# A change to a kernel

A Trainium2 kernel in raw Bass. Each change is traced through the code before it is run; then its result is given, and at the end why.

## The inputs

From the reference program:

~~~python
D_MODEL = 2048
BATCH = 1
SEQ = 128
DEPTH = 2
DEC_BATCH = 1
DEC_SEQ = 128
PAST_LEN = 128
GRID_W = 64
N_MIXERS = 2
NA_HEADS = 16
NA_HEAD_DIM = D_MODEL // NA_HEADS
NA_WIN_ROWS = 8
NA_WIN_COLS = 16
GLA_HEADS = 4
GLA_KEY_DIM = D_MODEL // 2
GLA_VAL_DIM = D_MODEL
GLA_DK = GLA_KEY_DIM // GLA_HEADS
GLA_DV = GLA_VAL_DIM // GLA_HEADS
GLA_GATE_RANK = 16
GLA_GATE_NORM = 16.0
GLA_CHUNK = 64
D_FF = 4 * D_MODEL
ROPE_THETA = 10000.0
EPS = 1e-6
ATTN_Q_BLOCK = 128
N_NA_LAYERS = (DEPTH + 1) // 2
N_GLA_LAYERS = DEPTH // 2
NEG_INF = -1e30
kernel_name = 'hybrid_natten_gla_diffusion_step'
_drawn_inputs = setup_inputs
def setup_inputs(seed: int = 0) -> dict:
    key = jax.random.key(seed)
    ks = jax.random.split(key, 24)
    nrm = lambda k, shape, s: jax.random.normal(k, shape, jnp.float32) * s
    d = D_MODEL
    return {
        'x_prompt': nrm(ks[0], (BATCH, SEQ, d), 1.0),
        'x_sample': nrm(ks[1], (DEC_BATCH, DEC_SEQ, d), 1.0),
        'cache_na_k': nrm(ks[2], (DEC_BATCH, N_NA_LAYERS, NA_HEADS, PAST_LEN, NA_HEAD_DIM), 1.0),
        'cache_na_v': nrm(ks[3], (DEC_BATCH, N_NA_LAYERS, NA_HEADS, PAST_LEN, NA_HEAD_DIM), 1.0),
        'state_gla': nrm(ks[4], (DEC_BATCH, N_GLA_LAYERS, 2, GLA_HEADS, GLA_DK, GLA_DV), 1.0),
        'c': nrm(ks[5], (DEC_BATCH, d), 1.0),
        'c_ctx': nrm(ks[6], (d,), 1.0),
        'w_ada': nrm(ks[7], (DEPTH, d, 6 * d), 0.5 * d ** -0.5),
        'b_ada': nrm(ks[8], (DEPTH, 6 * d), 0.01),
        'norm_g': 1.0 + nrm(ks[9], (DEPTH, 4, d), 0.01),
        'w_qkv_na': nrm(ks[10], (N_NA_LAYERS, d, 3 * d), d ** -0.5),
        'w_o_na': nrm(ks[11], (N_NA_LAYERS, d, d), d ** -0.5),
        'rpb_na': nrm(ks[12], (N_NA_LAYERS, NA_HEADS, 2 * NA_WIN_ROWS - 1, 2 * NA_WIN_COLS - 1), 0.1),
        'w_qkvg_gla': nrm(ks[13], (N_GLA_LAYERS, d, 2 * GLA_KEY_DIM + 2 * GLA_VAL_DIM), d ** -0.5),
        'w_a1_gla': nrm(ks[14], (N_GLA_LAYERS, 2, d, GLA_GATE_RANK), d ** -0.5),
        'w_a2_gla': nrm(ks[15], (N_GLA_LAYERS, 2, GLA_GATE_RANK, GLA_KEY_DIM), GLA_GATE_RANK ** -0.5),
        'b_a_gla': nrm(ks[16], (N_GLA_LAYERS, 2, GLA_KEY_DIM), 0.1),
        'g_head_gla': 1.0 + nrm(ks[17], (N_GLA_LAYERS, GLA_DV), 0.01),
        'w_o_gla': nrm(ks[18], (N_GLA_LAYERS, GLA_VAL_DIM, d), GLA_VAL_DIM ** -0.5),
        'w1_mlp': nrm(ks[19], (DEPTH, d, D_FF), d ** -0.5),
        'w2_mlp': nrm(ks[20], (DEPTH, D_FF, d), D_FF ** -0.5),
    }
def setup_inputs(seed=0):
    import zlib
    import numpy as np
    out = dict(_drawn_inputs(seed))
    spreads = {}
    factors = {'state_gla': 15.741,
     'norm_g': 3.66,
     'rpb_na': 4.019,
     'g_head_gla': 64.0,
     'cache_na_k': 8.0,
     'cache_na_v': 8.0}
    for name, (base, spread) in spreads.items():
        noise = np.random.default_rng([zlib.crc32(name.encode()), seed]).standard_normal(out[name].shape)
        drawn = base * np.exp(spread * noise) if base else spread * noise
        out[name] = __import__('jax').numpy.asarray(drawn.astype(out[name].dtype))
    for name, factor in factors.items():
        out[name] = (out[name] * factor).astype(out[name].dtype)
    return out
~~~

## The kernel

This version passes the check below. Parts that the changes do not touch are left out, as marked.

~~~python
import concourse.bass as bass
from concourse import mybir
from contextlib import ExitStack
import numpy as np
P = 128
D = 2048
KC = D // P
TOK = 128
T2 = 2 * TOK
FF = 4 * D
HID_GROUPS = FF // D
ADA = 6 * D
UNIT_ROWS = 1024
UKC = UNIT_ROWS // P
UC = 256
# ... lines 16 to 23 left out
DK = 256
DV = 512
KEY = GLA_H * DK
CHUNK = 64
# ... lines 28 to 33 left out
ADA_BLOCKS = ADA // P
# ... lines 35 to 47 left out
    after = [s > t, s < t]
# ... lines 49 to 58 left out
def build_program(nc, x_prompt, x_sample, cache_na_k, cache_na_v, state_gla, c, c_ctx, w_ada, b_ada, norm_g,
# ... lines 60 to 70 left out
    with ctx:
# ... lines 72 to 80 left out
        SCR = sb("SCR", [P, 3 * KC * T2])
# ... lines 82 to 84 left out
        X = sb("X", [P, 2, D])
# ... lines 86 to 104 left out
        S4 = KC * T2
        SQ = SCR[:, 0:S4].rearrange("p (c t) -> p c t", c=KC)
        Y = SCR[:, 2 * S4:3 * S4].rearrange("p (s n) -> p s n", s=2)
        YC = 512
        YN = D // YC
        JUNK = SCR[:, S4:S4 + 2 * YC].rearrange("p (b n) -> p b n", b=2)
        DIAG = SCR[:, S4 + 1024:S4 + 1280].rearrange("p (s n) -> p s n", s=2)
# ... lines 112 to 116 left out
        SMALL = SCR[:, S4 + 8 * T2:S4 + 8 * T2 + 4 * P].rearrange("p (a n) -> p a n", a=4)
        CE = SCR[:, S4 + 10 * T2:S4 + 10 * T2 + 32]
        CC = SCR[:, S4 + 11 * T2:S4 + 11 * T2 + 32]
# ... lines 120 to 127 left out
        FC = 512
        FG = FC // P
        FIRST = [x.rearrange("p (c n) -> p c n", c=4) for x in (
            ADW[:, 0, :], ADW[:, 1, :], SCR[:, 2 * S4:2 * S4 + UNIT], SCR[:, 2 * S4 + UNIT:3 * S4])]
# ... lines 132 to 137 left out
        M_MLP0 = M_WO0 + D // UC
        MLP_SLABS = 2 * HID_GROUPS * D // UC
        M_QKV1 = M_MLP0 + MLP_SLABS
        M_WO1 = M_QKV1 + 3 * D // UC
        M_MLP1 = M_WO1 + D // UC
        M_END = M_MLP1 + MLP_SLABS
        NB = D // UC // 2
        A_QKV0 = 2 * D // UC
        A_WO0 = A_QKV0 + M_WO0 - M_REST
        A_MLP0 = 5 * D // UC + 1
        PU = NB + 2
        QU = 4
        GU = PU + QU
        QUADS0, QUADS1 = HID_GROUPS - 1, 2
        SKIP = QUADS0 * QU
        A_QKV1 = A_MLP0 + HID_GROUPS * PU + 1
        A_WO1 = A_QKV1 + 2 * NB
        A_MLP1 = A_WO1 + 3
        A_END = 2 * ADA // UC
        BETWEEN = {0: A_MLP0 - 1, 1: A_QKV1 - 1, 2: A_MLP1 - 1}
        QUAD_UNITS = [A_MLP0 + GU * g + PU for g in range(QUADS0)] + [A_MLP1 + SKIP, A_END - QU]
        assert A_MLP1 + SKIP + 2 * QU - 1 == A_END
# ... lines 160 to 180 left out
        h_ready = sem("h_ready")
# ... lines 182 to 187 left out
        SQUARED = {key: number + 1 for number, key in enumerate(SQUARES)}
        sumsq = sem("sumsq")
        std_ready = sem("std_ready")
        x_ready = sem("x_ready")
# ... lines 192 to 195 left out
        y_zero = sem("y_zero")
# ... lines 197 to 205 left out
        GAINY = [x[:, 0:S4].rearrange("p (b n) -> p b n", b=2) for x in (TMP, TMP, SCR, TMP)]
        XJUNK = [x[:, S4 + 4 * YC:S4 + 6 * YC].rearrange("p (b n) -> p b n", b=2) for x in (TMP, TMP, SCR)]
        YG3 = [x[:, S4 + 6 * YC:S4 + 8 * YC].rearrange("p (b n) -> p b n", b=2) for x in (TMP, TMP, SCR, TMP)]
        YJUNK = [x[:, S4:S4 + 2 * YC].rearrange("p (b n) -> p b n", b=2) for x in (TMP, TMP, SCR, TMP)]
# ... lines 210 to 218 left out
        def out_units(g, n, a):
            return () if a is None else tuple((g * PU + (a + NB + at), g * GU + (a + NB + at)) for at in PLAN_MLP[n])
        mod_rows = nc.dram_tensor("mod_rows", [2 * ADA // UC, 2, 2, 4, P], f32, kind="Internal").ap()
        FLUSHES = [(A_QKV0, 32, A_WO0, 0), (32, 40, 40, 0), (40, 64, 64 - 2 * QU, 2), (64, 80, A_WO1, QUADS0),
                   (80, 88, 88 - SKIP, QUADS0), (88, A_END, A_MLP1, QUADS0 + QUADS1)]
# ... lines 224 to 227 left out
        PICK = [CB[:, 1408 + 32 * b:1440 + 32 * b] for b in range(2)]
        XF = X[:, :, :].rearrange("p b n -> p (b n)")
        QN = QU * UC
        QACC = [XF[:, QN * b:QN * b + QN] for b in range(2)]
        QH = QN
        QTILE = [XF[:, 2 * QN + QH * q:2 * QN + QH * q + QH] for q in range(2 * QN // QH)]
        x_park = nc.dram_tensor("x_park", [P, 2 * D], f32, kind="Internal").ap()
        quad_in = [sem(f"quad_in{q}") for q in range(2 * QN // QH)]
# ... lines 236 to 242 stand in the diff
        x_parked, x_back, pick_ready = sem("x_parked"), sem("x_back"), sem("pick_ready")
        NORM_OF = ((0, 0, 1, 2), (1, 0, 3, 5), (2, 1, 1, 2), (3, 1, 3, 5))
        def rows_stored(a):
            return a * 32 - A_QKV0 * 32
        def gained(f, b, n):
            return YG3[f][:, b, :] if n == YN - 1 else Y[:, b, YC * n:YC * n + YC]
        def norm_number(f, b, pre):
            return 4 * f + 2 * b + 1 + pre if f < 3 else 4 * f + b + 1
        def output_base(m):
            return m + 4 * NB * (HID_GROUPS - 1) + 2 * NB
        def evacuated(m0, n, b):
            return m0 * 2 + (4 + 2 * sum(EVAC_INCS[:n]) + EVAC_INCS[n] * (b + 1))
# ... lines 255 to 260 left out
        HEAD_AT = {h + 2: h for h in range(TAIL)}
        PROBS_AT = {r + 1: h for r, h in HEAD_AT.items()}
        W = 2 * DH
        OQ = SCR[:, 0:S4].rearrange("p (h t) -> p h t", h=NA_H)
        O_HI = HIDF[:, S4:2 * S4].rearrange("p (c t) -> p c t", c=KC)
        O_LO = HIDF[:, 0:S4].rearrange("p (c t) -> p c t", c=KC)
        RING = SCR[:, 2 * S4:3 * S4]
        KR = [RING[:, 512 * j:512 * j + 512].rearrange("p (h t) -> p h t", h=2) for j in range(2)]
        VR = [RING[:, 1024 + 512 * j:1536 + 512 * j].rearrange("p (s n) -> p s n", s=2) for j in range(2)]
        FIRST_V = SCR[:, S4:S4 + 1024 * FV].rearrange("p (v s n) -> p v s n", v=FV, s=2)
# ... lines 271 to 296 left out
        def attention_tensor(pe, unit, feature_body, token_body, ada_rows):
# ... lines 298 to 342 left out
            def between(r):
                h, before = HEAD_AT.get(r), PROBS_AT.get(r)
                def point(q):
                    if q == 0 and before is not None:
                        turn_probs(before)
                    if q == 1:
                        if h is not None:
# ... lines 350 to 355 left out
                    if q == 2:
                        if h is not None:
                            cache_scores(h)
                        if before is not None:
                            outputs(before).then_inc(o_done, 1)
# ... lines 361 to 374 left out
            for r, (kind, j) in enumerate(ORDER):
                for u in range(2):
                    unit(M_REST + r, (M_REST + r) % 2, u, token_body if kind == "V" else feature_body, None, between(r))
# ... lines 378 to 381 left out
        def attention_scalar(act, split_hi, ada_row, store_row):
# ... lines 383 to 411 left out
            for r in range(SLABS):
                m, s = M_REST + r + 1, (M_REST + r + 1) % 2
                h, before = HEAD_AT.get(r), PROBS_AT.get(r)
                if before is not None:
                    turned_probs(before)
                heads = (TAIL, TAIL + 1) if r == LAST else () if h is None else (h,)
# ... lines 418 to 428 left out
                if before is not None and before % 4 == 3:
                    o_hi(before // 4)
# ... lines 431 to 434 left out
        def attention_vector(dve, split_lo, evacuate, halves):
# ... lines 436 to 453 left out
            def o_lo(q):
                dve.wait_ge(sem("o_hi"), q + 1)
                h = slice(4 * q, 4 * q + 4)
                tt(O_LO[:, h, :], OQ[:, h, :], O_HI[:, h, :].bitcast(f32), ALU.subtract).then_inc(h_ready, 1)
            def evacuate_slab(r):
# ... lines 459 to 461 left out
                elif kind == "K":
# ... lines 463 to 466 left out
            for r in range(SLABS):
                m, s = M_REST + r + 1, (M_REST + r + 1) % 2
                h, before = HEAD_AT.get(r), PROBS_AT.get(r)
                if r:
                    evacuate_slab(r - 1)
                    done = PROBS_AT.get(r - 1)
                    if done is not None and done % 4 == 3:
                        o_lo(done // 4)
                split_lo(m, s, UNIT, (0,))
                heads = (TAIL, TAIL + 1) if r == LAST else () if h is None else (h,)
                for x in heads:
                    maxima(x)
                if before is not None:
                    copy_out(before)
# ... lines 481 to 516 left out
        QKB = [SCR[:, 1024 * b:1024 * b + 1024].rearrange("p (x s n) -> p x s n", x=2, s=2) for b in range(2)]
        VG = SCR[:, S4:2 * S4].rearrange("p (s n) -> p s n", s=2)
        GG = SCR[:, 2 * S4:3 * S4].rearrange("p (s n) -> p s n", s=2)
        A1 = SCR[:, 2 * S4:2 * S4 + KC * 64].rearrange("p (c n) -> p c n", c=KC)
        LOWR = SCR[0:64, 2 * S4 + 1024:2 * S4 + 1536].rearrange("p (d n) -> p d n", d=2)
# ... lines 522 to 530 left out
        ROT = [SCR[:, 2048 + P * x:2048 + P * x + P].rearrange("p (h n) -> p h n", h=2) for x in range(2)]
        ATTSUM = [SCR[:, 2304 + P * t:2304 + P * t + P] for t in range(2)]
        FINAL = [SCR[:, 2560 + DV * x:2560 + DV * x + DV] for x in range(2)]
        QST = SCR[:, 3584:4096]
# ... lines 535 to 537 left out
        EG = [SCR[:, 512 * b:512 * b + 512].rearrange("p (s n) -> p s n", s=2) for b in range(2)]
        GHEAD = SCR[:, 1024:1024 + DV]
        GLA_SQUARE = SCR[:, 2 * S4 + 1536:2 * S4 + 2048]
# ... lines 541 to 547 left out
        R_QK, R_ITEM, R_G = D // UC, D // UC + 2, 2 * D // UC
# ... lines 549 to 555 left out
        def gate_evacuated(g):
            if g >= GATES_WIDE:
                return slab_evacuated(R_G + g)
            return 4 + 2 * (M_QKV1 + R_G) + 2 * sum(GATE_INCS[:g // 2 + 1])
# ... lines 560 to 571 left out
        def gla_tensor(pe, unit, wide_unit, body):
# ... lines 573 to 614 left out
            def inner(n):
# ... lines 616 to 618 left out
                for d in range(2):
                    for j in range(2):
                        at = DK * d + P * j
                        mm(ATT_B[:, P * d:P * d + P], KDEC[:, at:at + P], QDEC[:, at:at + P], start=(j == 0),
                           stop=(j == 1))
                for d in range(2):
                    keys = slice(CHUNK * d, CHUNK * d + CHUNK)
                    q = CHUNK * (1 - d)
                    for j in range(2):
                        at = DK * d + P * j + q
                        end = mm(ATT_B[keys, P * d + q:P * d + q + CHUNK], KENDF[:, d, j, :], QDEC[:, at:at + CHUNK],
                                 start=(j == 0), stop=(j == 1))
                end.then_inc(sem("gla_att"), 1)
            def final_state(i, x):
# ... lines 633 to 635 left out
                elif i:
# ... lines 637 to 653 left out
            def turn_out(h):
                pe.wait_ge(gla_mul, 2 * h + 2)
                if h >= 2:
                    pe.wait_ge(h_ready, 4 * 4 + h - 1)
                else:
                    pe.wait_ge(gla_saved, ITEMS)
                for k in range(4 * h, 4 * h + 4):
                    bank = OUT_TB[2 * (h % 2) + (k % 4) // 2]
                    for s in range(2):
                        at = T2 * (k % 2) + TOK * s
                        end = turn(bank[:, at:at + TOK], VG[:, s, P * k:P * k + P], IDENT)
                end.then_inc(sem("gla_out_turned"), 1)
            def between(r):
                n = r - R_ITEM
                i, t = n // 2, n % 2
                def point(p):
# ... lines 670 to 683 left out
                    if p == 1:
                        if t:
                            final_state(i, 2)
                        elif n:
# ... lines 688 to 700 left out
            for i in range(GLA_H):
                first = R_QK + 2 * i
                pe.wait_ge(bank_free, evacuated(M_QKV1 + R_QK, i - 2, 1) if i > 1 else (M_QKV1 + R_QK) * 2 + 2)
                points = [between(first), between(first + 1)]
# ... lines 705 to 708 left out
            for i in range(len(GATE_INCS)):
                first = R_G + 2 * i
                pe.wait_ge(bank_free, (M_QKV1 + R_G) * 2 + 2 + 2 * i)
                points = [between(first), between(first + 1)]
                for x in range(4):
                    wide_unit(M_QKV1 + R_G, i, x, FULL(HM), WIDE, lambda x, b: points[x // 2](2 * (x % 2) + b))
            for r in range(R_G + GATES_WIDE, 3 * D // UC):
                for u in range(2):
                    unit(M_QKV1 + r, r % 2, u, body, None, between(r))
            turn_out(2)
            return turn_out
        def gla_scalar(act, split_hi):
# ... lines 721 to 764 left out
            for r in range(R_QK, 3 * D // UC):
# ... lines 766 to 770 left out
                if 0 <= n < ITEMS:
# ... lines 772 to 775 left out
                    elif n:
# ... lines 777 to 798 left out
        def gla_vector(dve, link, split_lo, evacuate):
# ... lines 800 to 805 left out
            def gate(n):
# ... lines 807 to 809 left out
                for d in range(2):
                    at = CHUNK - 1 + d
                    end = nc.vector.tensor_copy(
                        decay[:, d, :, 1 - d],
                        QDEC[:, DK * d:DK * d + DK].rearrange("p (j t) -> p j t", j=2)[:, :, at])
# ... lines 815 to 864 left out
            def out_lo(h):
# ... lines 866 to 871 left out
                end.then_inc(h_ready, 1)
# ... lines 873 to 928 left out
        def gla_pool(pool):
# ... lines 930 to 935 left out
            pool.wait_ge(hid_done, HID_GROUPS * KC + 2)
# ... lines 937 to 942 left out
            pool.wait_ge(x_ready, 16)
# ... lines 944 to 985 left out
        def _(sp):
            def load_slab(m, w, row, col):
                for u in range(2):
                    sp.wait_ge(lo_done, m * 2 + u + 1)
                    src = w[ds(row + u * UNIT_ROWS, UNIT_ROWS), ds(col, UC)].rearrange("(c p) n -> p c n", p=P)
                    sp.dma_start(RAW[:, u, :].rearrange("p (c n) -> p c n", c=UKC), src).then_inc(raw_in[u], 16)
            def load_ada(a, layer, col):
                for u in range(2):
                    sp.wait_ge(ada0_used if u == 0 else ada_done, a + 1)
                    src = w_ada[layer, u * UNIT_ROWS:(u + 1) * UNIT_ROWS, ds(col, UC)] \
                        .rearrange("(c p) n -> p c n", p=P)
                    sp.dma_start(ADW[:, u, :].rearrange("p (c n) -> p c n", c=UKC), src).then_inc(ada_in[u], 16)
            def stream(m, bodies, w, row, ada, a=0, layer=0, a_first=0):
                with sp.Fori(0, bodies) as i:
# ... lines 1000 to 1003 left out
            def load_out(m0, n, w, row, parts=range(4), ada=None, col=0):
                for x in parts:
                    sp.wait_ge(lo_done, m0 * 2 + (4 * n + x + 1))
                    src = w[ds(row + x * YC, YC), col + YC * n:col + YC * n + YC].rearrange("(c p) n -> p c n", p=P)
# ... lines 1008 to 1011 left out
            def load_first(t, v):
                j, shift = t // 2, t % 2
                col = (1 - shift) * D + FC * j
                if t:
                    sp.wait_ge(first_used, 4 * (t - 1) + v + 1)
                src = w_ada[0, 4 * P * v:4 * P * (v + 1), col:col + FC].rearrange("(c p) n -> p c n", p=P)
                sp.dma_start(FIRST[v], src).then_inc(first_in[v], 16)
            def load_first_weights(q):
                j, v, u = q // FV, q % FV, q % 2
                col = 2 * D + FC * v
                sp.wait_ge(lo_done, M_QKV0 * 2 + q + 1)
                src = wq0[FC * j:FC * j + FC, col:col + FC].rearrange("(c p) n -> p c n", p=P)
# ... lines 1024 to 1052 left out
            def plan_ada(plan, first, layer):
                def ada(q):
                    if q < len(plan):
                        load_ada(first + plan[q], layer, (first + plan[q]) * UC + layer * (SKIP * UC - ADA))
# ... lines 1057 to 1061 left out
            def mlp_group(g, layer, m, a, at, more=False):
                def unit_ada(i, x):
                    if a is not None:
                        load_ada(g * PU + i + (a + x), at, g * (GU * UC) + i * UC + ((a + x) * UC - at * ADA))
                with sp.Fori(0, NB) as i:
                    for s in range(2):
                        load_slab(g * (4 * NB) + i * 2 + (m + s), w1_mlp[layer], 0, g * D + i * (2 * UC) + s * UC)
                        if s == 0:
                            unit_ada(i, 0)
                for n in range(YN):
                    plan = with_between(PLAN_MLP, n) if more else PLAN_MLP[n]
                    def ada(q):
                        if q < len(plan):
                            unit_ada(0, NB + plan[q])
                    load_out(g * (4 * NB) + (m + 2 * NB), n, w2_mlp[layer], g * D, range(4), ada)
            mlp_group(0, 0, M_MLP0, A_MLP0, 0)
            with sp.Fori(1, HID_GROUPS - 1) as g:
                mlp_group(g, 0, M_MLP0, A_MLP0, 1)
            mlp_group(HID_GROUPS - 1, 0, M_MLP0, A_MLP0, 1, True)
# ... lines 1081 to 1093 left out
            with sp.Fori(len(GATE_INCS), NB) as i:
# ... lines 1095 to 1099 left out
            with sp.Fori(0, HID_GROUPS) as g:
                mlp_group(g, 1, M_MLP1, None, 1)
            for q in range(8):
                s, cols = q // 4, slice(YC * (q % 4), YC * (q % 4) + YC)
                sp.wait_ge(x_ready, 8 * 3 + q + 1)
# ... lines 1105 to 1107 left out
        def _(pe):
# ... lines 1109 to 1113 left out
            def unit(m, s, u, passes, quarter=None, between=None):
                slot = 2 * s + u
                hi = WHI[:, slot, :].rearrange("p (c n) -> p c n", c=UKC)
                lo = WLO[:, slot, :].rearrange("p (c n) -> p c n", c=UKC)
                low_from = len(passes) - 1
                pe.wait_ge(hi_done if low_from else lo_done, m * 2 + u + (1 if low_from else 3))
                if quarter:
                    for part in range(2):
                        quarter(2 * u + part)
                        for number, body in enumerate(passes):
                            if part == 0 and number and number == low_from:
                                pe.wait_ge(lo_done, m * 2 + u + 3)
                            for b in range(2):
                                if u == 0 and part == 0 and number == 0:
                                    pe.wait_ge(bank_free, m * 2 + b + 1)
                                for k in range(4 * part, 4 * part + 4):
                                    end = body(MAIN[2 * s + b], hi, lo, b, UKC * u + k, k, u == 0 and k == 0,
                                               u == 1 and k == UKC - 1)
                                if number == low_from and part and u:
                                    end.then_inc(block_done, 1)
                                elif number == low_from and part and b:
                                    end.then_inc(unit0_used, 1)
                    return
                for b in range(2):
# ... lines 1138 to 1140 left out
                    for number, body in enumerate(passes):
                        if b == 0 and number and number == low_from:
                            pe.wait_ge(lo_done, m * 2 + u + 3)
                        for k in range(UKC):
                            first, last = u == 0 and k == 0, u == 1 and k == UKC - 1
                            end = body(bank, hi, lo, b, UKC * u + k, k, first, last)
                    if u == 1:
                        end.then_inc(block_done, 1)
                    elif b == 1:
# ... lines 1150 to 1152 left out
            def features_out(act):
                def high(bank, hi, lo, b, kc, k, first, last):
                    return mm(bank[:, 0:2 * T2], hi[:, k, P * b:P * b + P], act[:, kc, 0:2 * T2], start=first, stop=False)
                def low(bank, hi, lo, b, kc, k, first, last):
                    return mm(bank[:, 0:T2], lo[:, k, P * b:P * b + P], act[:, kc, 0:T2], start=False, stop=last)
                return high, low
            def tokens_out(act):
                def body(bank, hi, lo, b, kc, k, first, last):
                    xh = act[:, kc, TOK * b:TOK * b + TOK]
                    xl = act[:, kc, T2 + TOK * b:T2 + TOK * b + TOK]
                    mm(bank[:, 0:UC], xh, hi[:, k, :], start=first, stop=False)
                    mm(bank[:, 0:UC], xh, lo[:, k, :], start=False, stop=False)
                    return mm(bank[:, 0:UC], xl, hi[:, k, :], start=False, stop=last)
# ... lines 1166 to 1179 left out
            def quad_rows(q):
                pe.wait_ge(quad_step, q * KC + (KC + 1))
                pe.wait_ge(quad_row, q + 1)
                for b in range(2):
                    for j in range(QU):
# ... lines 1185 to 1191 left out
            def step(m, s, body, ada=None, filled=None, banks_read=None):
                for u in range(2):
                    unit(m, s, u, body, filled)
                    if ada is not None and u == 0:
# ... lines 1196 to 1198 left out
            def stream(m, bodies, body, ada, a=0, filled=None, start=0, banks_read=None):
                with pe.Fori(start, bodies) as i:
                    for s in range(2):
                        step(i * 2 + (m + s), s, body, i * ada + (a + s) if s < ada else None, filled, banks_read)
            def filled(f):
                return lambda q: pe.wait_ge(h_ready, 4 * f + 1 + q)
# ... lines 1205 to 1220 left out
            def out_unit(m0, n, x, act, banks=YB, after=None):
                pe.wait_ge(lo_done, m0 * 2 + (4 * n + x + 3))
                for b in range(2):
# ... lines 1224 to 1226 left out
                    elif b:
# ... lines 1228 to 1235 left out
            def out_slab(m0, n, act, waits, between, f=None, banks=YB):
                pe.wait_ge(bank_free, evacuated(m0, n - 2, 1) if n > 1 else m0 * 2 + 2)
                if f is not None and n == YN - 1:
                    last_slab(m0, act, waits, between, f)
                    return
                for x in range(4):
# ... lines 1242 to 1244 left out
                    if f is not None and n == 0 and x == 2:
                        turn_rows(FLUSH_AT[f, n])
                    if f is not None and n == 0 and x == 3:
# ... lines 1248 to 1267 left out
            def planned_ada(first, plan):
                def between(n, x):
                    if first is not None and x % 2 == 0 and x // 2 < len(plan[n]):
                        ada_rows(first + plan[n][x // 2])
# ... lines 1272 to 1285 left out
            def turn_stream(f, b, quarters):
                banks, used, turned = ((PROMPT_TB, mod_x, prompt_turned), (SAMPLE_TB, mod_xs, sample_turned))[b]
                for g in quarters:
                    if g == 0:
                        pe.wait_ge(diag_ready, 2 * f + b)
                    pe.wait_ge(x_ready, 8 * (f - 1) + 4 * b + g + 1)
# ... lines 1292 to 1318 left out
            def first_select(t):
# ... lines 1320 to 1322 left out
                at = 2 * FG * (t % 2)
                for b in range(FG):
                    end = mm(FIRST_SELB[:, at + 2 * b:at + 2 * b + 2], FIRST_ROW[t % 2][:, P * b:P * b + P], SEL,
                             start=True, stop=True)
                end.then_inc(first_sel, 1)
            def first_unit(q):
                j, v, m, u = q // FV, q % FV, M_QKV0 + q // 2, q % 2
                pe.wait_ge(lo_done, m * 2 + u + 3)
                pe.wait_ge(h_ready, j + 1)
                hi, lo = (w[:, 2 * (m % 2) + u, :].rearrange("p (c n) -> p c n", c=FG) for w in (WHI, WLO))
                for b in range(2):
                    bank = psum[2 * v + b][:, :]
                    for k in range(FG):
                        kc = FG * j + k
                        xh, xl = (HM[:, kc, at:at + TOK] for at in (TOK * b, T2 + TOK * b))
# ... lines 1338 to 1361 left out
            last_outputs = attention_tensor(pe, unit, features_out(HM), tokens_out(HM), ada_rows)
# ... lines 1363 to 1369 left out
            def mlp(layer, m, a, f, first, groups, quads=None):
                with pe.Fori(first, groups) as g:
                    mlp_group(g, layer, m, a, f, None, quads)
            def mlp_group(g, layer, m, a, f, norm=None, quads=None):
                with pe.Fori(0, NB) as i:
                    for s in range(2):
                        slab = g * (4 * NB) + i * 2 + (m + s)
                        ada = g * PU + i + a if s == 0 and a is not None else None
# ... lines 1378 to 1384 stand in the diff
                             lambda x: pe.wait_ge(hid_done, g * KC + (layer * HID_GROUPS * KC + 4 * (x + 1) + 2)),
                             between, norm)
            mlp(0, M_MLP0, A_MLP0, 2, 0, QUADS0, 0)
            mlp_group(HID_GROUPS - 1, 0, M_MLP0, A_MLP0, 2, 1)
            turn_rest(2, output_base(M_MLP0))
            def value_ada(n, x):
                if n == 0 and x == 0:
# ... lines 1392 to 1397 left out
            turn_out = gla_tensor(pe, unit, out_unit, tokens_out(HM))
            def output_ada(n, x):
                if n == 0 and x == 0:
                    turn_out(3)
                if n == 0 and x == 1:
                    pe.wait_ge(h_ready, 4 * 4 + 3)
# ... lines 1404 to 1409 left out
            mlp(1, M_MLP1, None, 5, 0, QUADS1, QUADS0)
            mlp(1, M_MLP1, None, 5, QUADS1, HID_GROUPS - 1)
            mlp_group(HID_GROUPS - 1, 1, M_MLP1, None, 5, 3)
        @block.scalar
        def _(act):
            actv = nc.scalar.activation
            def split_hi(m, s, n=UNIT, units=range(2), keys=0):
                for u in units:
# ... lines 1418 to 1425 left out
            def ada_row(a, first=False, bank=ROWB):
                act.wait_ge(ada_done, a + 2)
                if not first:
                    act.wait_ge(row_out, rows_stored(a))
                actv(MROW[:, :], bank[:, 0:UC], ACT.Copy).then_inc(row_ready, 1)
            def store_row(a, unit):
                act.wait_ge(row_ready, a + 1)
                for b in range(2):
                    act.dma_start(mod_rows[ds(unit, 1), :, b].rearrange("o h j n -> (o j) h n"),
                                  MROW[b:P:32, :].rearrange("p (h n) -> p h n", h=2)).then_inc(row_out, 16)
            def quad_store(q, unit):
                act.wait_ge(quad_summed, q + 1)
                act.wait_ge(quad_out, q * (16 * QU) + 16)
                actv(QROW, ROWS_TB[:, 0:UC], ACT.Copy).then_inc(quad_row, 1)
                act.wait_ge(quad_row, q + 2)
                for j in range(QU):
                    act.dma_start(mod_rows[ds(unit + j, 1)].rearrange("o h b j n -> (o b j) h n"),
                                  QROW[32 * j:32 * j + 8, :].rearrange("p (h n) -> p h n", h=2)).then_inc(quad_out, 16)
            def fetch_rows(i):
                first, end, stored, quads = FLUSHES[i]
                act.wait_ge(row_out, rows_stored(stored))
                if quads:
                    act.wait_ge(quad_out, quads * (16 * QU) + 16)
                if i:
                    act.wait_ge(rows_summed, i)
                act.dma_start(ROWS[0:4 * (end - first), :],
                              mod_rows[first:end].rearrange("a h b j n -> (a h b) (j n)")).then_inc(rows_in, 16)
# ... lines 1453 to 1457 left out
            def step(m, s, ada=None, hidden=None, prefetch=True):
                if prefetch:
                    split_hi(m + 1, 1 - s)
                if ada is not None:
                    ada_row(ada[0])
                if hidden is not None:
                    round_hidden(*hidden)
                if ada is not None:
                    store_row(*ada)
            def square(x, f, n, b):
                at = SQUARED[x, f, n, b]
                row = {"x": XX, "y": YY, "g": GG2}[x]
                junk = JUNK if f < 0 else YJUNK[f]
                if at > 2:
                    act.wait_ge(squared, at - 2)
# ... lines 1473 to 1476 left out
                elif x == "y":
# ... lines 1478 to 1481 left out
                actv(junk[:, at % 2, :], src, ACT.Square, accum_out=ACC[:, row, b, n:n + 1]).then_inc(squared, 1)
# ... lines 1483 to 1486 left out
            def more_squares(f, parts):
                if f is not None and f < 3:
# ... lines 1489 to 1496 left out
            def out_slab(m0, n, ada=(), f=None, last=False, keys=0):
                m = m0 + 2 * n
                if n == 0 and f is not None:
# ... lines 1500 to 1503 left out
                if f is not None and n:
                    out_squares(m0, f, n - 1)
                for a, at in ada[:1]:
                    ada_row(a)
                    store_row(a, at)
                if f is not None and n == YN - 1:
                    more_squares(f, ("x2", "g0", "g1", "x3", "g2"))
                    return
                if not last:
                    split_hi(m + 2, 0, UNIT, range(2), keys)
                for a, at in ada[1:]:
                    ada_row(a)
                    store_row(a, at)
# ... lines 1517 to 1530 left out
            def modulate(f, shift, g):
                act.wait_ge(prompt_turned, 4 * f + g + 1)
                bank = PROMPT_TB[g % 2]
                for k in range(4 * g, 4 * g + 4):
                    at = P * (k % 4)
                    end = actv(SQ[:, k, 0:TOK], bank[:, at:at + P], ACT.Identity, bias=MODT[:, shift + k, 0:1],
# ... lines 1537 to 1599 left out
                for q in first_splits.get(2 * j, ()):
                    first_hi(q)
                first_row(2 * j + 1)
                modulate_group(0, 0, j)
                for q in late_splits.get(j, ()):
                    first_hi(q)
            split_hi(M_REST, M_REST % 2)
            attention_scalar(act, split_hi, ada_row, store_row)
# ... lines 1608 to 1645 stand in the diff
            ts = nc.vector.tensor_scalar
            own = sem("dve_own")
            count = [0]
            def link(ins):
                count[0] += 1
                ins.then_inc(own, 1)
                dve.wait_ge(own, count[0])
            dve.sem_inc(lo_done, 2 + 2 * M_QKV0)
            dve.sem_inc(bank_free, 2 * M_REST)
            dve.sem_inc(hid_done, 2)
            dve.sem_inc(quad_step, 1)
            def split_lo(m, s, n=UNIT, units=range(2)):
                for u in units:
# ... lines 1659 to 1666 left out
            def add_biases(i):
                first, end = 2 * FLUSHES[i][0], 2 * FLUSHES[i][1]
                dve.wait_ge(rows_turned, i + 1)
                tt(MODT[:, first:end, :], ROWS_TB[:, 0:2 * (end - first)].rearrange("p (k b) -> p k b", b=2),
                   BT[:, first:end].unsqueeze(2).broadcast_to([P, end - first, 2]), ALU.add).then_inc(mod_done, 1)
# ... lines 1672 to 1678 left out
            def to_blocks(dst, first):
                return lambda i, s: lambda bank, b: halves(
                    dst[:, ds(i * 4 + (first + 2 * s + b), 1), :].rearrange("p o t -> p (o t)"), bank)
            def to_tokens(dst, col):
                return lambda i, s: lambda bank, b: ts(
                    dst[:, b, ds(i * (2 * UC) + (col + s * UC), UC)], bank[:, 0:UC], 1.0, None, ALU.mult)
# ... lines 1685 to 1693 left out
            def cross(f, n, b):
                at = 8 * f + 2 * n + b + 1
                dve.wait_ge(y_gained, at)
                if f == 1:
                    dve.wait_ge(x_back, 16)
                if n:
                    dve.wait_ge(crossed, at - 2)
                nc.vector.scalar_tensor_tensor(XJUNK[f][:, b, :], gained(f, b, n), 1.0, X[:, b, YC * n:YC * n + YC], ALU.mult,
                                               ALU.mult, accum_out=ACC[:, XG, b, n:n + 1]).then_inc(crossed, 1)
            def quad_tile(q, k, slot, at):
                dve.wait_ge(quad_zero, q * 2 + 2)
                dve.wait_ge(quad_in[slot], q * (32 * PER_SLOT[slot]) + (at * 32 + 32))
                dve.wait_ge(quad_step, q * KC + (k + 1))
                for b in range(2):
                    scale = CS[:, ds(k, 1), b:b + 1].rearrange("p o n -> p (o n)")
                    end = nc.vector.scalar_tensor_tensor(QACC[b], QTILE[slot], scale, QACC[b], ALU.mult, ALU.add)
# ... lines 1710 to 1716 stand in the diff
                split_lo(m + 1, 1)
                quad_out_tile(quad, n, 0)
                flush = FLUSH_AT.get((f, n))
                if n == 1 and f is not None:
                    store_gain(f)
                if flush is not None:
                    sum_rows(flush)
                if f is not None:
                    if n >= 2:
                        for x in (range(2) if n == 2 else (2,)):
                            for b in range(2):
                                gain_y(f, x, b)
                    if n == 3 and f < 3:
                        for x in range(3):
                            for b in range(2):
                                cross(f, x, b)
# ... lines 1733 to 1739 stand in the diff
                    gain_post(*NORM_OF[f])
                for b in range(2):
                    evacuate_out(m, n, b, add, dst, banks, b + 7)
            def evacuate_out(m, n, b, add, dst, banks, ends):
                bank, y = banks[n % 2][b][:, :], dst[:, b, YC * n:YC * n + YC]
                dve.wait_ge(block_done, m * 2 + ends)
                if add:
                    end = tt(y, bank, y, ALU.add)
# ... lines 1748 to 1755 left out
            def gain(layer, norm, mod, plus):
                first = ADA_BLOCKS * layer + KC * mod
                ng = NGT[:, (4 * layer + norm) * KC:(4 * layer + norm + 1) * KC]
                link(ts(GAIN[:, :, :], MODT[:, first:first + KC, :], plus, None, ALU.add))
# ... lines 1760 to 1764 left out
            def residual(f, n, b):
# ... lines 1766 to 1769 left out
                nc.vector.scalar_tensor_tensor(x, gained(f, b, n), YR[:, b:b + 1], x, ALU.mult, ALU.add).then_inc(
                    x_ready, 1)
# ... lines 1772 to 1796 left out
            def both_norms(f, m0, add, layer, norm, mod):
                flush = FLUSH_AT.get((f, YN - 1))
                stream_norm(m0, f, 0, add)
                if flush is not None:
# ... lines 1801 to 1811 left out
                for g in range(4):
# ... lines 1813 to 1816 left out
                    for k in range(4 * g, 4 * g + 4):
                        at = P * (k % 4)
                        end = ts(SQ[:, k, TOK:T2], bank[:, at:at + P], GAIN[:, k, 1:2], MODT[:, shift + k, 1:2],
# ... lines 1820 to 1831 left out
            def modulated_lo(f, g):
                q = slice(4 * g, 4 * g + 4)
                dve.wait_ge(hm_hi, 4 * f + g + 1)
                tt(HM[:, q, T2:2 * T2], SQ[:, q, :], HM[:, q, 0:T2].bitcast(f32), ALU.subtract).then_inc(h_ready, 1)
# ... lines 1836 to 1854 left out
            def first_modt(t):
                j, shift = t // 2, t % 2
                first = (1 - shift) * KC + FG * j
                at = 2 * FG * (t % 2)
                dve.wait_ge(first_sel, t + 1)
                tt(MODT[:, first:first + FG, :], FIRST_SELB[:, at:at + 2 * FG].rearrange("p (b s) -> p b s", b=FG),
                   BT[:, first:first + FG].unsqueeze(2).broadcast_to([P, FG, 2]), ALU.add).then_inc(first_mod, 1)
# ... lines 1862 to 1898 left out
            both_norms(0, M_WO0, False, 0, 2, 4)
            def mlp(layer, m):
                quads, first = ((QUADS0, 0), (QUADS1, QUADS0))[layer]
                with dve.Fori(0, quads) as g:
                    mlp_group(g, layer, m, False, g + first)
                if quads < HID_GROUPS - 1:
                    with dve.Fori(quads, HID_GROUPS - 1) as g:
# ... lines 1906 to 1924 stand in the diff
                        halves(RELU[:, b, :], MAIN[2 * s + b]).then_inc(bank_free, 1)
                    for b in range(2):
                        dve.wait_ge(bank_free, slab * 2 + b + 5)
                        nc.vector.scalar_tensor_tensor(RELU[:, b, :], RELU[:, b, :], 0.0, RELU[:, b, :], ALU.max,
                                                       ALU.mult).then_inc(square_done, 1)
                    for b in range(2):
                        dve.wait_ge(hid_hi, k + b + 1)
                        tt(hid[b][:, T2:2 * T2], RELU[:, b, :], hid[b][:, 0:T2].bitcast(f32),
                           ALU.subtract).then_inc(hid_done, 1)
            dve.wait_ge(y_zero, 1)
            mlp(0, M_MLP0)
            both_norms(1, output_base(M_MLP0), True, 1, 0, 1)
# ... lines 1937 to 1944 left out
            dve.wait_ge(y_zero, 2)
            mlp(1, M_MLP1)
            stream_norm(output_base(M_MLP1), 3, 0, True)
            for n in range(YN):
                residual(3, n, 0)
            stream_norm(output_base(M_MLP1), 3, 1, True)
# ... lines 1951 to 1953 left out
        def _(pool):
# ... lines 1955 to 1978 left out
                sem("bias_ready"), 1)
            pool.wait_ge(sem("bias_ready"), 1)
            pool.dma_start(FLIP, t_window[:, P:2 * P]).then_inc(sem("flip_in"), 16)
            def load_gain(f):
                pool.wait_ge(gain_row, f + 1)
                pool.dma_start(gain_rows[f].rearrange("b (k n) -> k b n", k=KC), GAIN_ROW).then_inc(gain_stored, 16)
                pool.wait_ge(gain_stored, 16 * (f + 1))
# ... lines 1986 to 2009 stand in the diff
                nc.gpsimd.memset(PICK[1][:, 4:5], 1.0).then_inc(pick_ready, 1)
                pool.wait_ge(pick_ready, 2 * times)
                pool.wait_ge(x_parked, 16 * times)
            def return_x(quads):
                pool.wait_ge(quad_summed, quads)
                pool.dma_start(XF, x_park).then_inc(x_back, 16)
# ... lines 2016 to 2025 stand in the diff
            gla_pool(pool)
            pool.wait_ge(h_ready, 4 * 5)
# ... lines 2028 to 2038 stand in the diff
            for j in range(2):
                pool.wait_ge(newv_out[j], 16)
_INS = ['x_prompt', 'x_sample', 'cache_na_k', 'cache_na_v', 'state_gla', 'c', 'c_ctx', 'w_ada', 'b_ada', 'norm_g',
        'w_qkv_na', 'w_o_na', 'rpb_na', 'w_qkvg_gla', 'w_a1_gla', 'w_a2_gla', 'b_a_gla', 'g_head_gla', 'w_o_gla',
        'w1_mlp', 'w2_mlp']
_OUTS = [(1, TOK, D), (1, TOK, D), (1, 1, NA_H, TOK, DH), (1, 1, NA_H, TOK, DH), (1, 1, 2, GLA_H, DK, DV)]
def kernel(**inputs):
# ... lines 2046 to 2061 left out
~~~

## The check

Each version is built for the chip and then run in the instruction-level simulator with its race detector on. The run must end, and the outputs must be finite and agree with the reference within bounds. A version can fail by a data race, a semaphore race, a deadlock, NaN or inf, wrong values, a read of memory that it has not written, or a refusal by the build. The simulator fills memory that was never written with NaN and refuses most reads of bytes that still belong to an earlier tile.

## Change 1, to the kernel above

~~~diff
--- before.py
+++ after.py
@@ -236,7 +236,8 @@
         quad_step, quad_summed = sem("quad_step"), sem("quad_summed")
         quad_row, quad_out = sem("quad_row"), sem("quad_out")
         quad_zero = sem("quad_zero")
-        UP_TILES, OUT_TILES = 2 * NB, 2
+        OUT_TILES = (3, 3, 3, 1)
+        UP_TILES = KC - sum(OUT_TILES)
         QUAD_SLOT = [k % 2 for k in range(KC)]
         QUAD_BEFORE = [max((p for p in range(k) if QUAD_SLOT[p] == QUAD_SLOT[k]), default=None) for k in range(KC)]
         PER_SLOT = [QUAD_SLOT.count(s) for s in range(2)]
@@ -1378,7 +1379,7 @@
                         step(slab, s, features_out(HM), ada, filled(f), modulated(2 * layer + 1))
                 def between(n, x):
                     planned_ada(None if a is None else g * PU + (a + NB), PLAN_MLP)(n, x)
-                    if quads is not None and n == YN - 1 and x == 2:
+                    if quads is not None and n == YN - 1 and x == 3:
                         quad_rows(g + quads)
                 for n in range(YN):
                     out_slab(g * (4 * NB) + (m + 2 * NB), n, FULL(HID),
@@ -1608,38 +1609,34 @@
             for n in range(YN):
                 out_slab(M_WO0, n, tuple((A_WO0 + at, A_WO0 + at) for at in PLAN_WO0[n]), 0)
             finish_stage(M_WO0, 0, 0, 3)
-            def mlp(layer, m, a, quad_groups, quads):
-                last = a is None
-                with act.Fori(0, quad_groups) as g:
-                    mlp_group(g, layer, m, a)
-                    if last:
-                        quad_store(g + quads, g * (QU - 1) + QUAD_UNITS[quads])
-                    else:
-                        quad_store(g + quads, g * GU + QUAD_UNITS[quads])
-                if quad_groups < HID_GROUPS - 1:
-                    with act.Fori(quad_groups, HID_GROUPS - 1) as g:
-                        mlp_group(g, layer, m, a)
-                mlp_group(HID_GROUPS - 1, layer, m, a, True, last)
-            def mlp_group(g, layer, m, a, complete=False, last=False):
+            def mlp(layer, m, a, quads, units):
+                mlp_group(0, layer, m, a)
+                with act.Fori(1, HID_GROUPS - 1) as g:
+                    mlp_group(g, layer, m, a, (g + (quads - 1), g * units + (QUAD_UNITS[quads] - units)))
+                mlp_group(HID_GROUPS - 1, layer, m, a, (QUADS0 - 1, QUAD_UNITS[QUADS0 - 1]) if layer == 0 else None, True,
+                          layer == 1)
+            def mlp_group(g, layer, m, a, quad=None, complete=False, last=False):
                 with act.Fori(0, NB) as i:
                     for s in range(2):
                         slab = g * (4 * NB) + i * 2 + (m + s)
                         ada = (g * PU + i + a, g * GU + i + a) if s == 0 and a is not None else None
                         step(slab, s, ada, (g * KC + i * 4 + (layer * HID_GROUPS * KC + 2 * s), i, s))
+                if quad is not None:
+                    quad_store(*quad)
                 m0 = g * (4 * NB) + (m + 2 * NB)
                 f = 2 * layer + 1 if complete else None
                 for n in range(YN):
                     out_slab(m0, n, out_units(g, n, a), f, last and n == YN - 1)
                 if complete:
                     finish_stage(m0, f, 1, 0)
-            mlp(0, M_MLP0, A_MLP0, QUADS0, 0)
+            mlp(0, M_MLP0, A_MLP0, 0, GU)
             for n in range(YN):
                 out_slab(M_QKV1, n, tuple((A_QKV1 + at, A_QKV1 + SKIP + at) for at in PLAN_V[n]), None, False, 1 if n == YN - 1 else 0)
             gla_scalar(act, split_hi)
             for n in range(YN):
                 out_slab(M_WO1, n, tuple((A_WO1 + at, A_WO1 + SKIP + at) for at in PLAN_WO[n]), 2)
             finish_stage(M_WO1, 2, 1, 3)
-            mlp(1, M_MLP1, None, QUADS1, QUADS0)
+            mlp(1, M_MLP1, None, QUADS0, QU - 1)
         @block.vector
         def _(dve):
             tt = nc.vector.tensor_tensor
@@ -1710,7 +1707,7 @@
                 end.then_inc(quad_step, 1)
             def quad_out_tile(q, n, x):
                 if q is not None:
-                    k = UP_TILES + OUT_TILES * n + x
+                    k = UP_TILES + sum(OUT_TILES[:n]) + x
                     quad_tile(q, k, QUAD_SLOT[k], QUAD_SLOT[:k].count(QUAD_SLOT[k]))
             def out_slab(m0, n, add, f=None, last=False, dst=Y, banks=YB, quad=None):
                 m = m0 + 2 * n
@@ -1733,7 +1730,7 @@
                     if n == YN - 1:
                         return
                 split_lo(m + 2, 0)
-                for x in range(1, OUT_TILES):
+                for x in range(1, OUT_TILES[n]):
                     quad_out_tile(quad, n, x)
                 if flush is not None:
                     add_biases(flush)
@@ -1906,19 +1903,25 @@
                         mlp_group(g, layer, m)
                 mlp_group(HID_GROUPS - 1, layer, m, True)
             def mlp_group(g, layer, m, complete=False, quad=None):
-                with dve.Fori(0, NB) as i:
-                    hidden_body(g, i, layer, m, quad)
+                if quad is None:
+                    with dve.Fori(0, NB) as i:
+                        hidden_body(g, i, layer, m)
+                else:
+                    hidden_body(g, 0, layer, m, quad, (1,))
+                    with dve.Fori(1, NB - 1) as i:
+                        hidden_body(g, i, layer, m, quad, (0, 1))
+                    hidden_body(g, NB - 1, layer, m, quad, (0,))
                 for n in range(YN):
                     out_slab(g * (4 * NB) + (m + 2 * NB), n, True, 2 * layer + 1 if complete else None,
                              complete and layer and n == YN - 1, quad=quad)
-            def hidden_body(g, i, layer, m, quad):
+            def hidden_body(g, i, layer, m, quad=None, tiles=()):
                 for s in range(2):
                     slab = g * (4 * NB) + i * 2 + (m + s)
                     k = g * KC + i * 4 + (layer * HID_GROUPS * KC + 2 * s)
                     hid = [HID[:, ds(i * 4 + (2 * s + b), 1), :].rearrange("p o t -> p (o t)") for b in range(2)]
                     split_lo(slab + 1, 1 - s)
-                    if quad is not None:
-                        quad_tile(quad, i * 2 + s, s, i)
+                    if s in tiles:
+                        quad_tile(quad, i * 2 + (s - 1), 1 - s, i + (s - 1))
                     for b in range(2):
                         dve.wait_ge(hid_done, k + b + 1)
                         dve.wait_ge(block_done, slab * 2 + b + 5)
@@ -1986,24 +1989,38 @@
                 for b in range(2):
                     pool.dma_start(GAINY[f][:, b, :], gain_rows[f, b:b + 1, :].partition_broadcast(P)).then_inc(
                         gain_in, 16)
-            def quad(q):
+            def quad_load(q, k):
+                slot, before = QUAD_SLOT[k], QUAD_BEFORE[k]
+                if before is not None:
+                    pool.wait_ge(quad_step, KC * q + before + 2)
+                elif q:
+                    pool.wait_ge(quad_step, KC * (q - 1) + KC - 2 + slot + 2)
+                unit, end, edge = QUAD_UNITS[q], QUAD_UNITS[q] + QU, ADA // UC
+                middle = edge if unit < edge < end else unit + QU // 2
+                for first, last in ((unit, middle), (middle, end)):
+                    at, col = (first - unit) * UC, first % edge * UC
+                    n = (last - first) * UC
+                    pool.dma_start(QTILE[slot][:, at:at + n],
+                                   w_ada[first // edge, P * k:P * k + P, col:col + n]).then_inc(quad_in[slot], 16)
+            def quad(q, after_first=None):
+                for k in range(2):
+                    quad_load(q, k)
                 if q:
                     pool.wait_ge(quad_summed, q)
                 for b in range(2):
                     nc.gpsimd.memset(QACC[b], 0.0).then_inc(quad_zero, 1)
-                for k in range(KC):
-                    slot, before = QUAD_SLOT[k], QUAD_BEFORE[k]
-                    if before is not None:
-                        pool.wait_ge(quad_step, KC * q + before + 2)
-                    unit, end, edge = QUAD_UNITS[q], QUAD_UNITS[q] + QU, ADA // UC
-                    middle = edge if unit < edge < end else unit + QU // 2
-                    for first, last in ((unit, middle), (middle, end)):
-                        at, col = (first - unit) * UC, first % edge * UC
-                        n = (last - first) * UC
-                        pool.dma_start(QTILE[slot][:, at:at + n],
-                                       w_ada[first // edge, P * k:P * k + P, col:col + n]).then_inc(quad_in[slot], 16)
-            def park_x(times):
+                if after_first:
+                    after_first()
+                for k in range(2, KC):
+                    quad_load(q, k)
+            def clear_y():
+                for part in range(4):
+                    end = nc.gpsimd.memset(SCR[:, 2 * S4 + 1024 * part:2 * S4 + 1024 * part + 1024], 0.0)
+                end.then_inc(y_zero, 1)
+            def park_x(times, f):
+                pool.wait_ge(x_ready, 8 * f)
                 pool.dma_start(x_park, XF).then_inc(x_parked, 16)
+                pool.wait_ge(h_ready, 4 * (f + 2))
                 nc.gpsimd.memset(CB[:, 1408:1472], 0.0).then_inc(pick_ready, 1)
                 pool.wait_ge(pick_ready, 2 * times - 1)
                 nc.gpsimd.memset(PICK[0][:, 0:1], 1.0)
@@ -2016,10 +2033,9 @@
             attention_pool(pool)
             pool.wait_ge(h_ready, 4 * 2)
             load_gain(0)
-            pool.wait_ge(h_ready, 4 * 3)
-            nc.gpsimd.memset(SCR[:, 2 * S4:3 * S4], 0.0).then_inc(y_zero, 1)
-            park_x(1)
-            for q in range(QUADS0):
+            park_x(1, 1)
+            quad(0, clear_y)
+            for q in range(1, QUADS0):
                 quad(q)
             return_x(QUADS0)
             load_gain(1)
@@ -2028,11 +2044,9 @@
             for b in range(2):
                 pool.wait_ge(gla_final_out[b], 16 * 2 * GLA_H)
             load_gain(2)
-            pool.wait_ge(h_ready, 4 * 6)
-            nc.gpsimd.memset(SCR[:, 2 * S4:3 * S4], 0.0).then_inc(y_zero, 1)
-            park_x(2)
-            for q in range(QUADS0, QUADS0 + QUADS1):
-                quad(q)
+            park_x(2, 3)
+            quad(QUADS0, clear_y)
+            quad(QUADS0 + 1)
             return_x(QUADS0 + QUADS1)
             load_gain(3)
             pool.wait_ge(newk_out, 16 * (NA_H // 2))
~~~

### Trace

1. The hunks, in order.
 - Constants: `OUT_TILES` becomes `(3, 3, 3, 1)`, and `UP_TILES = KC - sum(OUT_TILES)`.
 - Tensor engine: `quad_rows(g + quads)` moves from x == 2 to x == 3 of the last out slab. It uses `quad_step`, `quad_row` and the ROWS_TB bank.
 - Scalar engine: `quad_store` moves into the following group, after its hidden loop. New unit arithmetic feeds `mod_rows`; it uses `quad_summed`, `quad_row` and `quad_out`.
 - Vector engine: `quad_out_tile` and `out_slab` index tiles through the tuple. `mlp_group` peels the first and last hidden bodies, with `tiles` selecting halves.
 - Pool: `quad_load` is split out and the first two tiles of a quad load early. `clear_y` becomes four memsets issued after those loads. `park_x(times, f)` waits on `x_ready`, parks, then waits on `h_ready`.
 - Pool callers: the explicit waits `h_ready, 4 * 3` and `h_ready, 4 * 6` go, replaced by `park_x(1, 1)` and `park_x(2, 3)`.

2. Tile numbering. KC = 16, NB = 4, and the tuple sums to 10, so UP_TILES = 6. In `hidden_body`, `quad_tile(quad, i * 2 + (s - 1), 1 - s, i + (s - 1))` gives:
 - i = 0, s = 1: k 0, slot 0, at 0.
 - i = 1: k 1, slot 1, at 0; then k 2, slot 0, at 1.
 - i = 2: k 3, slot 1, at 1; then k 4, slot 0, at 2.
 - i = 3, s = 0: k 5, slot 1, at 2.
 The out slabs then take 6 to 8, 9 to 11, 12 to 14, and 15. Slot equals k % 2 and `at` equals k // 2 throughout, so each of the 16 tiles is used once and in order.

3. Slot reuse in `quad_load`. `quad_step` is seeded with 1 by `dve.sem_inc(quad_step, 1)`, so it reads 16q + k + 2 after tile k of quad q. Within a quad, tile k waits for `KC * q + before + 2`, which is the completion of tile k - 2. For the early loads of q = 1, slot 0 waits for 16 and slot 1 for 17. These are tiles 14 and 15 of quad 0, whose values are 16 and 17. Each tile raises `quad_in[slot]` by 32, and the reader waits for `q * 256 + at * 32 + 32`. No later load of a slot is in flight when the reader waits. This closes.

4. Accumulator. The early loads touch only QTILE. The QACC memsets still follow `pool.wait_ge(quad_summed, q)`, and the vector engine waits for `quad_zero, q * 2 + 2`. This closes too.

5. Could the delayed store deadlock against `quad_rows`? Quad 0's matmuls run in group 0 at n = 3 and its store in group 1 after the hidden loop. `quad_rows(1)`, at the end of group 1, needs `quad_row` at 2, which that store gives. Quad 2 is stored in the last group by `(QUADS0 - 1, QUAD_UNITS[QUADS0 - 1])`.
 Units in layer 0: g = 1 gives QUAD_UNITS[0], and g = 2 gives that plus GU. In layer 1: g = 1 gives QUAD_UNITS[3], and g = 2 adds QU - 1 = 3. The assert `A_MLP1 + SKIP + 2 * QU - 1 == A_END` makes QUAD_UNITS[4] exactly 3 above. All five quads are stored once. The FLUSH_AT table is left out, so the order of flush against store in the last group stays unjudged.

6. Does `clear_y` after the first loads block the vector engine? The vector engine waits for `y_zero` before `mlp(0, ...)`. Before `clear_y`, pool waits only on park semaphores and finished quads, none of which needs that MLP. There is no cycle.

7. First call, `park_x(1, 1)`. The `x_ready, 8` wait covers residual 0: `turn_stream` numbers the quarters `8 * (f - 1) + 4 * b + g + 1`, that is 1 to 8 for f = 1. The wait on `h_ready, 4 * (f + 2)` is 12. The increments so far are 4 from the first norm, 4 from the attention `o_lo`, and 4 from the norm before the first MLP (`mlp(0, M_MLP0, A_MLP0, 2, ...)` with `filled(2)` waits 9 to 12). Thus 12 means that norm has finished and X is free to be overwritten. It equals the removed wait, 4 * 3.

8. Second call, `park_x(2, 3)`. The `x_ready, 24` wait is residual 2 complete, which is right for parking. The next wait is `h_ready, 4 * (3 + 2)` = 20. Is 20 the norm before the second MLP?
 The norm before QKV1 gives 13 to 16. The GLA outputs in `out_lo` each do `end.then_inc(h_ready, 1)` and give 17 to 20; `turn_out` confirms it with `pe.wait_ge(h_ready, 4 * 4 + h - 1)`. The norm before the second MLP gives 21 to 24, since `mlp(1, M_MLP1, None, 5, ...)` uses `filled(5)`. The removed wait was 4 * 6 = 24. So the new one is four short: pool itself has already passed `pool.wait_ge(h_ready, 4 * 5)` before `load_gain(2)`. The `h_ready` wait orders nothing here.

9. What is overwritten early? After `x_parked`, `quad(QUADS0, clear_y)` issues `quad_load(3, 0)` and `quad_load(3, 1)`. These write QTILE[0] and QTILE[1], which are XF[:, 2048:4096], the whole of X[:, 1, :]. Their waits are `quad_step` at 48 and 49, met in layer 0. The memsets of QACC, after `quad_summed, 3` (also long met), overwrite X[:, 0, :].
 The other side is the tensor engine's `turn_stream(3, b, quarters)`. It waits for `x_ready, 8 * (f - 1) + 4 * b + g + 1`, values 17 to 24, and turns X into the PSUM banks that `modulate` and `both_norms` read. Its reading lines are partly left out, but its wait on `x_ready` and the banks PROMPT_TB and SAMPLE_TB place the reads of X there.

10. Does another chain order those reads before pool's writes? Pool's `x_ready` at 24 comes from the vector engine's residual, which comes before the turn of the last sample quarter, not after it. `x_parked` belongs to pool's own DMA, and `pick_ready` to its own memsets. Only `h_ready` 21 to 24, through turned banks, `hm_hi` and `modulated_lo`, comes after the turns. The last sample quarter can be turned only once 24 is reached, the same value that releases pool. The Trainium skill's architecture page says the engines run in parallel and synchronize only through semaphores, so the park DMA's latency is not an order.

11. Remaining place: Y in `clear_y`. The residuals, its last readers, are finished at `x_ready` 24, so the four memsets hit dead bytes; the last one carries the increment. Their operands are SBUF slices of 1024 columns.

12. Weighing. The tile counts, slots, stores and first park hold. The second park waits for a count the GLA outputs already met, so quad 3's loads and the QACC memsets overwrite X with nothing to order them after the tensor engine's turns. A race detector should report that whatever the timing. If the write lands early, values would be wrong as well, but the unordered access is met first. The forecast is a data race on X.

Verdict before the run: it fails with a data race (chance of passing: 5 in 100).

### Result

The version failed with a data race.

~~~text
RaceCondition: Single-core race (core 0)
WRITE(X) without proper synchronization with prior op READ(X) which is PE instruction #8921, but this WRITE is only synchronized with PE instructions through #8920. The current op is SDMA packets on SWDGE queue 0 (qPoolDynamic) engines 0,1,2,3,4,5,6,7,8,9,10,11,12,13,14,15 (#196 on engine 0).
Prior Instruction I-8466 :  PE Matmult wait:S[x_ready]>=22 out=[dt.float32@PS7_set:[[512, 128], [1, 128]]] in=[dt.float32@SCR_set+5248:[[12288, 128], [1, 128]], dt.float32@X_set+2560:[[4096, 128], [1, 128]]] start_tensor_calc=True stop_tensor_calc=True tile_size=(128, 128) tile_position=(0, 0) 
Current Instruction I-16822 :  PL DMACopy out=[dt.float32@X_set+2560:[[4096, 128], [1, 512]]] in=[dt.float32@in_w_ada_set+25176832:[[12288, 128], [1, 512]]] queue=qPoolDynamic mode=Copy oob_is_err=True cce_op=AluOpType.bypass single_packet=False ant_dge_precooked=False  update:S[quad_in0]+=16
~~~

## Trying a fix

Steps 8 to 10 found this: `park_x(2, 3)` waits for `h_ready` 20, not 24. The Matmult waiting `x_ready` 22 is f = 3, b = 1, g = 1, reading X from 2560; the DMA on `quad_in0` writes 512 columns there, the second half of QTILE[0].

~~~diff
--- before.py
+++ after.py
@@ -2021,5 +2021,5 @@
                 pool.wait_ge(x_ready, 8 * f)
                 pool.dma_start(x_park, XF).then_inc(x_parked, 16)
-                pool.wait_ge(h_ready, 4 * (f + 2))
+                pool.wait_ge(h_ready, 12 * times)
                 nc.gpsimd.memset(CB[:, 1408:1472], 0.0).then_inc(pick_ready, 1)
                 pool.wait_ge(pick_ready, 2 * times - 1)
~~~

The wait becomes 12 and 24, the two counts of the old code. At 24 the turns of X have been read and modulated, so the loads, the QACC memsets and `clear_y` follow them. Parking still starts at `x_ready` 24, as the change wants. No semaphore total changes. The remaining risk is a fault in layer 1's late stores or flushes that the race hid; layer 0 ran the same shape without a report. Chance of passing: 90 in 100.

The patched version passed the check.

The run confirms that the wait at 24 removes the race and that no later fault shows in the simulator; the patched version was not run on a chip. The patch cures the fault and gives up no part of the change: `x_park` is still filled from `x_ready` 24 on. `12 * times` fits only because the two counts are 12 and 24; a third call would need its own count. No hunk was tested alone.

## Why change 1 failed

The deciding rule is the Trainium skill's, in its architecture page: the engines run in parallel and synchronize only through semaphores. A wait for a count that the same engine has already waited for adds no order, as long as the semaphore is not lowered in between. Before the change, `pool.wait_ge(h_ready, 4 * 6)` stood before the second park and so before every write to X that follows it. A chip could overwrite X before the turn; not run.

The trace in hindsight. Step 8 decided it: 20 is the count that the GLA outputs reach, 24 the one needed. Step 9 named the right buffer and reader.

Step 10 is false in "Only `h_ready` 21 to 24 [...] comes after the turns": the message says that this write is already synchronized with PE through #8920, one before the turn named. So PE work up to there is ordered, likely with the turns of sample quarter 0 in it, and likely through `x_ready`, whose raising lines are partly left out. For the turn named, the claim holds.

Step 12 inherits this in "the QACC memsets overwrite X with nothing to order them": QACC covers `X[:, 0, :]`, whose prompt turns likely lie at or before #8920.

Step 9 rested on left-out reading lines, and the message settles them. The flush order doubted in step 5 passes in the patched version.

To carry over. When separate waits on a counting semaphore are folded into one formula of a helper's argument, work out the value for each call and check which producer reaches it. Here other stages raise the same semaphore between the two calls, so the count does not rise by 4 with each `f`.
